# A change to a kernel

A Trainium2 kernel in Tile. Each change is traced through the code before it is run; then its result is given, and at the end why.

## The inputs

From the reference program:

~~~python
D_MODEL = 1024
BATCH = 1
SEQ = 1024
DEPTH = 1
GRID_W = 64
N_HEADS = 8
HEAD_DIM = 64
ATTN_WIDTH = N_HEADS * HEAD_DIM
CONV_WIDTH = D_MODEL // 2
CONV_K = 3
WIN_ROWS_MAX = 8
WIN_COLS = 16
Q_COL_BLOCK = 16
KEY_COL_SPAN = 32
D_FF = 4 * D_MODEL
EPS = 1e-6
NEG_INF = -1e30
PROJ_SPLITS = [ATTN_WIDTH, ATTN_WIDTH, ATTN_WIDTH, CONV_WIDTH, CONV_WIDTH, CONV_WIDTH, D_MODEL]
PROJ_WIDTH = 3 * ATTN_WIDTH + 3 * CONV_WIDTH + 2 * D_MODEL
kernel_name = "hybrid_natten2d_shortconv_gated_encoder"
_drawn_inputs = setup_inputs
def setup_inputs(seed: int = 0) -> dict:
    key = jax.random.key(seed)
    ks = jax.random.split(key, 16)
    f32 = jnp.float32
    def nrm(k, shape, scale):
        return jax.random.normal(k, shape, f32) * scale
    return {
        "x": nrm(ks[0], (BATCH, SEQ, D_MODEL), 1.0),
        "norm1_g": 1.0 + nrm(ks[1], (DEPTH, D_MODEL), 0.02),
        "w_in": nrm(ks[2], (DEPTH, D_MODEL, PROJ_WIDTH), D_MODEL ** -0.5),
        "q_norm_g": 1.0 + nrm(ks[3], (DEPTH, HEAD_DIM), 0.02),
        "k_norm_g": 1.0 + nrm(ks[4], (DEPTH, HEAD_DIM), 0.02),
        "rpb": nrm(ks[5], (DEPTH, N_HEADS, 2 * WIN_ROWS_MAX - 1, 2 * WIN_COLS - 1), 0.5),
        "conv_w": nrm(ks[6], (DEPTH, CONV_K, CONV_WIDTH), CONV_K ** -0.5),
        "w_attn_branch": nrm(ks[7], (DEPTH, ATTN_WIDTH, D_MODEL), ATTN_WIDTH ** -0.5),
        "w_conv_branch": nrm(ks[8], (DEPTH, CONV_WIDTH, D_MODEL), CONV_WIDTH ** -0.5),
        "w_o": nrm(ks[9], (DEPTH, D_MODEL, D_MODEL), D_MODEL ** -0.5),
        "norm2_g": 1.0 + nrm(ks[10], (DEPTH, D_MODEL), 0.02),
        "w_mlp_in": nrm(ks[11], (DEPTH, D_MODEL, D_FF), D_MODEL ** -0.5),
        "w_mlp_out": nrm(ks[12], (DEPTH, D_FF, D_MODEL), D_FF ** -0.5),
    }
def setup_inputs(seed=0):
    import zlib
    import numpy as np
    out = dict(_drawn_inputs(seed))
    spreads = {}
    factors = {'norm1_g': 2.842, 'q_norm_g': 22.906, 'k_norm_g': 28.354, 'norm2_g': 12.19, 'rpb': 34.065}
    for name, (base, spread) in spreads.items():
        noise = np.random.default_rng([zlib.crc32(name.encode()), seed]).standard_normal(out[name].shape)
        drawn = base * np.exp(spread * noise) if base else spread * noise
        out[name] = __import__('jax').numpy.asarray(drawn.astype(out[name].dtype))
    for name, factor in factors.items():
        out[name] = (out[name] * factor).astype(out[name].dtype)
    return out
~~~

## The kernel

This version passes the check below. Parts that the changes do not touch are left out, as marked.

~~~python
from contextlib import ExitStack
from itertools import islice
import numpy as np
import concourse.bass as bass
import concourse.tile as tile
from concourse import mybir
from concourse._compat import with_exitstack
F32 = mybir.dt.float32
F16 = mybir.dt.float16
BF16 = mybir.dt.bfloat16
I32 = mybir.dt.int32
AF = mybir.ActivationFunctionType
OP = mybir.AluOpType
AX = mybir.AxisListType.X
D = 1024
S = 1024
H = 8
HD = 64
FF = 4096
EPS = 1e-6
NEG = -1e30
EXP = 0x7F800000
def plan():
    def block(w, groups, per=2, tiles=8, first=0):
        return [(w, first + k, per, groups) for k in range(0, tiles, per)]
    p = [(("V", j), block("w_in", [(1024 + 256 * j, 256)], 4)) for j in range(2)]
    p += [(("Q", 0), block("w_in", [(0, 512)])), (("K", 0), block("w_in", [(512, 512)]))]
    p += [(("C", j), block("w_in", [(c + 128 * j, 128) for c in (2048, 2560, 1536)])) for j in range(4)]
    branch = lambda j: [((k, j), block(w, [(256 * j, 256)], 4, 4)) for k, w in (("A", "w_a"), ("B", "w_b"))]
    for n in range(8):
        p.append((("S" if n else "G", n), block("w_in", [(3072 + 128 * n, 128), (4096 + 128 * n, 128)], 4)))
# ... lines 32 to 34 left out
    for q in range(16):
        p.append((("1", q), block("w_1", [(128 * q, 128), (2048 + 128 * q, 128)], 4)))
    for s in range(4):
        p.append((("2", s), [("w_2", 4 * s + k, 2, [(c, 512)]) for c in (0, 512) for k in (0, 2)]))
        p.append((("X", s), [("w_2", 16 + 4 * s + k, 2, [(c, 512)]) for c in (0, 512) for k in (0, 2)]))
    return p
@with_exitstack
def encoder_block(ctx: ExitStack, tc: tile.TileContext, x, weights, cols, gqk, rel, masks, out):
    nc = tc.nc
    V, A, G, T, SP = nc.vector, nc.scalar, nc.gpsimd, nc.tensor, nc.sync
    base = ctx.enter_context(tc.tile_pool(name="base", bufs=1))
    rawp = ctx.enter_context(tc.tile_pool(name="rawp", bufs=5))
    wsp = ctx.enter_context(tc.tile_pool(name="wsp", bufs=2))
    dram = ctx.enter_context(tc.tile_pool(name="dram", bufs=1, space=bass.MemoryType.DRAM))
    psum = ctx.enter_context(tc.tile_pool(name="psum", bufs=2, space=bass.MemoryType.PSUM))
    ctx.enter_context(tc.manual_schedule())
    banks = {"d": 3, "s": 3, "o": 2}
    def bank(tag):
        return psum.tile([128, 512], F32, name="ps_" + tag, tag=tag, bufs=banks[tag])
    def bank16(tag):
        return psum.tile([128, 1024], F16, name="ps16_" + tag, tag=tag, bufs=banks[tag])
    rc = [0]
# ... lines 57 to 65 stand in the diff
            assert kind != "keep"
            a[1] = a[0]
        a[1] += n
        return slice(a[1] - n, a[1])
    def keep(n=1):
        return cols_of("keep", n)
    def tmp(n=1):
        return cols_of("tmp", n)
    def at(c, i, n=1):
        return slice(c.start + i, c.start + i + n)
    def mul(a, b, out=None):
        out = out or tmp(a.stop - a.start)
        V.tensor_tensor(sc[:, out], sc[:, a], sc[:, b], op=OP.mult)
        return out
    def pow2(mx, top, s, inv, floor=True, more=0):
# ... lines 81 to 88 left out
    fg, bg = [], []
# ... lines 90 to 95 left out
    def step(n=1):
        for _ in range(n):
            for g in list(fg):
                if not advance(g):
                    fg.remove(g)
    def tick(n=1):
        for _ in range(n):
            i = 0
            while i < len(bg):
                r = advance(bg[i])
                if not r:
                    bg.pop(i)
                elif r == WAIT and side[0]:
                    i += 1
                else:
                    break
# ... lines 112 to 115 left out
    def fill():
        i = 0
        while i < len(bg):
            r = advance(bg[i])
            if not r:
                bg.pop(i)
# ... lines 122 to 128 left out
    def drain():
        while fg:
            step()
    def flush():
        forced[0] = True
        while bg:
            tick()
            step()
        forced[0] = False
    late, units, forced, side = [], [0], [False], [False]
    work = [0]
    def apart(mark, n=3, of=units):
        while of[0] < mark + n and not forced[0]:
            yield WAIT
    def built(*chs):
        forced[0] = True
        while not all(ch.split for ch in chs):
            tick()
            step()
        forced[0] = False
    ones, turn = base.tile([128, 132], BF16, name="ones"), [0]
# ... lines 150 to 153 left out
    def all_sum(a, out, bk, floor, lag=1):
        T.matmul(bk[:, 0:1], ones[:, 0:128], a, start=True, stop=True)
        yield
        yield from apart(units[0], lag)
        V.tensor_scalar(sc[:, out], bk[:, 0:1], floor, None, op0=OP.max)
        yield
    def unit(mms, post=None, steps=0, ticks=0):
        for ps, l, r, a, b in mms:
            T.matmul(ps, l, r, start=a, stop=b)
        units[0] += 1
        work[0] += len(mms) * mms[0][0].shape[-1]
        settle()
        if post:
            late.append(post)
        for i in range(max(steps, ticks)):
            if i < steps:
                step()
            if i < ticks:
                tick()
    def settle():
        while late:
            late.pop(0)()
    wpool = {"ws": wsp}
    loads, loaded, done, vhome, held, limit = [], [0], [0], [], [0], [10 ** 6]
    def load_into(t, ch, p):
        m = ch.widths[p][0] * ch.widths[p][1]
        n = m // (1 + (ch.half == 0 and p == 1))
        for o in range(0, m, n):
            SP.dma_start(t[:, o:o + n], bass.AP(tensor=weights.tensor, offset=weights.offset + ch.offs[p] + o,
                                                ap=[[m, 128], [1, n]]))
    def load_upto(n):
        while loaded[0] < min(n - held[0], limit[0], len(loads)):
# ... lines 186 to 189 left out
            ch.raw.append(t)
    class Chunk:
        def __init__(self, kind, widths, tag, rows, half, more):
            self.kind, self.bank = kind, {"Q": "o", "K": "s", "C": "d"}.get(kind)
# ... lines 194 to 196 left out
            self.split = False
        def prep(self):
            n = len(self.widths)
            nk = sum(k for k, _ in self.widths)
            rm, a, b, s = (cols_of("prep", i) for i in (nk, 1, 1, 1))
            self.inv = keep()
            tot = sum(k * w for k, w in self.widths)
            if self.kind in "QKCG":
                self.parts = wsp.tile([128, 2, tot], F16, name="w16_ws", tag="ws")
                for p, (k, w) in enumerate(self.widths):
                    while len(self.raw) <= p:
                        yield WAIT
                    A.activation(self.parts[:, 1, :k * w].bitcast(BF16), self.raw[p][:, :k * w], AF.Square,
                                 accum_out=sc[:, at(rm, p)])
                    spend(0, 300 + k * w * 7 // 8)
                    yield
# ... lines 213 to 219 stand in the diff
                yield from self.largest(rm, a, b)
                yield from pow2(b, 14, s, self.inv, False, more=self.more)
            V.tensor_scalar(sc[:, rm], sc[:, self.rows], sc[:, s], None, op0=OP.mult)
            yield
            while done[0] < self.first or self.tag not in wpool:
                yield WAIT
            if self.kind not in "QKCG":
                self.parts = wpool[self.tag].tile([128, 2, tot], F16, name="w16_" + self.tag, tag=self.tag)
            f = o = 0
            todo = []
            for p, (k, w) in enumerate(self.widths):
                todo.append((p, [(i * w, w, rm.start + o + i) for i in range(k)], f))
                f += k * w
                o += k
            prev = None
            for it in todo + [None]:
                if prev:
                    p, parts, f = prev
                    for o, m, c in parts:
                        hi, lo = (self.parts[:, w, f + o:f + o + m] for w in range(2))
                        V.scalar_tensor_tensor(lo, self.raw[p][:, o:o + m], sc[:, c:c + 1], hi,
                                               op0=OP.mult, op1=OP.subtract)
# ... lines 242 to 244 left out
                if it:
                    p, parts, f = it
                    spend(0, sum(m * 7 // 8 + 120 for _, m, _ in parts))
                    for o, m, c in parts:
                        A.activation(self.parts[:, 0, f + o:f + o + m], self.raw[p][:, o:o + m], AF.Copy,
                                     scale=sc[:, c:c + 1])
                prev = it
                self.split = it is None
                yield
        def largest(self, rm, a, b):
            o = 0
            for p, (k, w) in enumerate(self.widths):
                while len(self.raw) <= p:
                    yield WAIT
                V.tensor_reduce(sc[:, at(rm, o, k)], self.raw[p][:, :k * w].rearrange("p (k w) -> p k w", k=k),
                                axis=AX, op=OP.max, apply_absolute_value=True)
# ... lines 261 to 263 left out
            while not self.ready:
                yield WAIT
            mul(rm, self.rows, rm)
            yield
            V.tensor_reduce(sc[:, a], sc[:, rm], axis=AX, op=OP.max, apply_absolute_value=True)
            c = ones_col()
            V.tensor_copy(c, sc[:, a])
            yield from apart(units[0], 3 if self.kind != "O" else 1 + (self is cO[1]))
            yield from all_sum(c, b, bank(self.bank) if self.bank else anybank(), 1e-30)
    def push(*chunks):
        for ch in chunks:
            bg.append(ch.prep())
    rowsA, rowsB, rowsM = keep(4), keep(4), keep(8)
    consts = keep(28)
    g1, g2, gm2 = at(consts, 0, 8), at(consts, 20, 8), keep()
    rows = {"A": lambda j: rowsA, "B": lambda j: rowsB, "O": lambda j: rowsM}
    chunks, offset = {}, 0
    for (kind, j), pieces in plan():
        ch = chunks[kind, j] = Chunk(kind, [(nk, sum(n for _, n in cs)) for _, _, nk, cs in pieces],
                                     {"A": "wa", "B": "wb"}.get(kind, "ws"), rows.get(kind, lambda j: g1)(j),
                                     j if kind == "V" else None, 9 if kind in "VQKCGS" else 0)
        ch.first = len(loads)
        for p, (k, w) in enumerate(ch.widths):
            ch.offs.append(offset)
            if kind != "X" and (kind, j) != ("1", 0) and (kind, j, p) != ("1", 1, 1):
                loads.append((ch, p))
            offset += 128 * k * w
    cG, cS = chunks["G", 0], {n: chunks["S", n] for n in range(1, 8)}
    cV, cConv, cA, cB, cO, c1, c2, c2x = ([chunks[k, j] for j in range(n)] for k, n in
                                              (("V", 2), ("C", 4), ("A", 4), ("B", 4), ("O", 2),
                                               ("1", 16), ("2", 4), ("X", 4)))
    cQ, cK = chunks["Q", 0], chunks["K", 0]
    cG.bank = cA[0].bank = cB[0].bank = "d"
    pqk, pln = ExitStack(), ExitStack()
    wqk = pqk.enter_context(tc.tile_pool(name="pqk", bufs=2, side="right"))
    w1p = pln.enter_context(tc.tile_pool(name="pln", bufs=2, side="right"))
    xt = base.tile([128, 8, D], F32, name="xt", tag="Q")
    u16 = base.tile([128, 4, 2, D], F16, name="u16", tag="K")
    def load_x(b):
        SP.dma_start(xt[:, b], x[b * 128:(b + 1) * 128, :])
    gq = wqk.tile([128, 2, HD], F32, name="gq", bufs=1)
# ... lines 305 to 311 stand in the diff
    load_upto(2)
    load_x(1)
    load_x(2)
    load_upto(4)
    for b in 6, 3, 7, 4:
        load_x(b)
    SP.dma_start(gq.rearrange("p a d -> p (a d)"), bass.AP(tensor=gqk.tensor, offset=gqk.offset,
                                                           ap=[[0, 128], [1, 2 * HD]]))
    idi = w1p.tile([128, 128], I32, name="idi", bufs=1)
    G.iota(idi, pattern=[[1, 128]], base=0, channel_multiplier=-1)
    identf = w1p.tile([128, 128], F32, name="identf", bufs=1)
    V.tensor_scalar(identf, idi, 0.0, None, op0=OP.is_equal)
    UT = base.tile([128, 2, 8, S], F16, name="uT", tag="U")
    VT = base.tile([128, 8, 2, 512], F16, name="vT", tag="V")
    def gain(g, top, s, inv):
        m = tmp()
        V.tensor_reduce(sc[:, m], g, axis=AX, op=OP.max, apply_absolute_value=True)
# ... lines 329 to 331 left out
        yield from pow2(m, top, s, inv, floor=False)
    def rstd(ss, n, y, top):
        k = ss.stop - ss.start
        v, q = tmp(k), tmp(k)
        V.tensor_scalar(sc[:, v], sc[:, ss], 4.0 ** -top / n, 4.0 ** -top * EPS, op0=OP.mult, op1=OP.add)
        A.activation(sc[:, q], sc[:, v], AF.Sqrt)
        yield
        V.reciprocal(sc[:, y], sc[:, q])
        yield
        V.scalar_tensor_tensor(sc[:, q], sc[:, y], -0.5, sc[:, y], op0=OP.mult, op1=OP.mult)
        yield
        mul(q, v, q)
        yield
        V.scalar_tensor_tensor(sc[:, y], sc[:, q], 1.5, sc[:, y], op0=OP.add, op1=OP.mult)
        yield
# ... lines 347 to 353 stand in the diff
        yield
        V.tensor_scalar(sci[:, ss], sci[:, ss], 1.0, float(1 << 23), op0=OP.mult, op1=OP.add)
        yield
        V.tensor_scalar(sci[:, ss], sci[:, ss], 1, EXP, op0=OP.logical_shift_right, op1=OP.bitwise_and)
        yield
        V.tensor_scalar(sci[:, s], sci[:, ss], -1.0, float((190 + top) << 23), op0=OP.mult, op1=OP.add)
        V.tensor_scalar(sci[:, inv], sci[:, ss], 1.0, float((64 - top - more) << 23), op0=OP.mult, op1=OP.add)
        yield
    def norm(xin, sq, u, y, pool):
        ss = tmp()
        A.activation(sq, xin, AF.Square, accum_out=sc[:, ss])
        yield
        yield from rpow(ss, D, y, 9)
        if pool:
            G.tensor_scalar(u[:, 0], xin, sc[:, y], 1.0, op0=OP.mult, op1=OP.mult)
        else:
            A.activation(u[:, 0], xin, AF.Copy, scale=sc[:, y])
        yield
        V.scalar_tensor_tensor(u[:, 1], xin, sc[:, y], u[:, 0], op0=OP.mult, op1=OP.subtract)
    def ln_turn(u16, b, dst):
        SP.dma_start_transpose(dst[:, :, :, b * 128:(b + 1) * 128].rearrange("p s k t -> p (s k) t"),
                               u16.rearrange("p s k -> p (s k)"))
    PASSES = ((0, 0), (0, 1), (1, 0))
    def group(ps, pairs):
        return [(ps, l, r, i == 0, i == len(pairs) - 1) for i, (l, r) in enumerate(pairs)]
    def tok_mms(ps, act, b, ch, nk, w, c, n=512):
        return group(ps, [(act(sa, k)[:, b * 128:(b + 1) * 128], ch.parts[:, sw, k * w + c:k * w + c + n])
                          for k in range(nk) for sa, sw in PASSES])
    def ch_mms(ps, act, half, ch, nk, w, c):
        return group(ps, [(ch.parts[:, sw, k * w + c:k * w + c + 128], act(sa, k)[:, half * 512:half * 512 + 512])
                          for k in range(nk) for sw, sa in PASSES])
    actU = lambda s, k: UT[:, s, k]
    sgq, isgq = keep(), keep()
    sq = w1p.tile([128, D], F32, name="sq", bufs=1)
    ys = keep(8)
# ... lines 389 to 424 stand in the diff
    def qk_gain():
        g = gq[:, 0]
# ... lines 427 to 432 stand in the diff
    def v_unit(b, ticks):
        ps = bank("ds"[ORDER.index(b) % 2])
        order = [(k, p) for k in range(8) for p in PASSES]
        if b == 2:
            order.sort(key=lambda o: o[1] == HL)
        def post():
            hi, lo = (VT[:, b, s] for s in range(2))
            A.activation(hi, ps, AF.Copy, scale=2.0 ** -20)
            V.scalar_tensor_tensor(lo, ps, 2.0 ** -20, hi, op0=OP.mult, op1=OP.subtract)
        unit(group(ps, [(UT[:, sa, k, b * 128:(b + 1) * 128], vhome[0][:, :, sw, k * 256:(k + 1) * 256])
                        for k, (sa, sw) in order]), post, 0, ticks)
    def v_begin(ch):
        ch.rm, ch.a, ch.b, ch.s = (cols_of("prep", i) for i in (8, 1, 1, 1))
        ch.inv = keep()
# ... lines 447 to 453 left out
    def v_part(ch, s, ks):
        for k in ks:
            p, o = k // 4, k % 4 * 256
            hi, lo = (ch.parts[:, w, k * 256:(k + 1) * 256] for w in range(2))
            raw, c = ch.raw[p][:, o:o + 256], sc[:, at(ch.rm, k)]
            if s == 0:
                A.activation(hi, raw, AF.Copy, scale=c)
            else:
                V.scalar_tensor_tensor(lo, raw, c, hi, op0=OP.mult, op1=OP.subtract)
# ... lines 463 to 467 left out
    def native_turn(b):
        pts = [bank("o") for _ in range(2)]
        for k in range(8):
            T.transpose(pts[k // 4][:, k % 4 * 128:k % 4 * 128 + 128], xt[:, b, k * 128:(k + 1) * 128], identf)
        for k in range(4 if b else 8):
            A.activation(xT[b][:, k], pts[k // 4][:, k % 4 * 128:k % 4 * 128 + 128], AF.Copy, scale=sc[:, at(g1, k)])
        if b:
            V.tensor_tensor(xT[b][:, 4:], pts[1].rearrange("p (k t) -> p k t", k=4),
                            sc[:, at(g1, 4, 4)][:, :, None].to_broadcast([128, 4, 128]), op=OP.mult)
    def native(b, j, ks):
        if (b, j) not in vps:
            vps[b, j] = bank("ds"[b])
# ... lines 480 to 482 left out
        if ks[-1] == 7:
            units[0] += 1
    def v_post(b, j, s):
        hi, lo = (VT[:, b, w, 256 * j:256 * j + 256] for w in range(2))
        if s == 0:
            raised[b, j] = tmp()
            V.scalar_tensor_tensor(sc[:, raised[b, j]], sc[:, at(ys, b)], 2.0 ** -20, sc[:, cV[j].s],
                                   op0=OP.mult, op1=OP.mult)
            A.activation(hi, vps[b, j][:, :256], AF.Copy, scale=sc[:, raised[b, j]])
        else:
            V.scalar_tensor_tensor(lo, vps[b, j][:, :256], sc[:, raised[b, j]], hi, op0=OP.mult, op1=OP.subtract)
    def largest(ch, k, n):
        V.tensor_reduce(sc[:, at(ch.rm, k, n)], ch.raw[k // 4][:, k % 4 * 256:(k % 4 + n) * 256].rearrange(
            "p (k w) -> p k w", k=n), axis=AX, op=OP.max, apply_absolute_value=True)
    def v_largest(ch):
        mul(ch.rm, g1, ch.rm)
        V.tensor_reduce(sc[:, ch.a], sc[:, ch.rm], axis=AX, op=OP.max, apply_absolute_value=True)
        ch.c = ones_col()
# ... lines 501 to 504 left out
    v0.sum, v1.sum = bank("d"), bank("s")
    vhome.append(wsp.tile([128, 2, 2, 2048], F16, name="w16_v", tag="ws"))
# ... lines 507 to 534 left out
    V.tensor_reduce(sc[:, gm2], sc[:, g1], axis=AX, op=OP.max, apply_absolute_value=True)
    mul(gm2, gm2, gm2)
# ... lines 537 to 549 left out
    push(cQ)
# ... lines 551 to 562 left out
    v_unit(2, 0)
    settle()
    for b in 4, 5:
        ln_step(b)
        turn_row(b)
    load_upto(done[0] + 5)
    sform_rows(2)
    sform_sums(2)
    tick(2)
    v_unit(6, 0)
    settle()
    tick()
    v_unit(3, 0)
    sform_rows(3)
    sform_sums(3)
    tick(2)
    v_unit(7, 1)
    for b in 0, 1:
# ... lines 581 to 592 stand in the diff
        m = wbias.tile([128, 2, 384], F32, name="biasm")
        return t, m
    def bias_make(t, m, e):
# ... lines 596 to 648 stand in the diff
            base2 = ctx.enter_context(tc.tile_pool(name="base2", bufs=1))
            BT = base2.tile([128, 2, 4, S], F16, name="bT", tag="B")
# ... lines 651 to 666 stand in the diff
    def conv_start(j):
        ch = cConv[j]
        ch.cwj = cols_of("prep", 3)
# ... lines 670 to 683 stand in the diff
    forced[0] = True
    tick(8)
    forced[0] = False
    pqk.close()
    p2 = ExitStack()
    w2p = p2.enter_context(tc.tile_pool(name="p2", bufs=2, reuse_waits="tile"))
    def perm(t, half=None):
        v = t.rearrange("p (r b c) -> p b r c", r=16, b=8)
        return v if half is None else v[:, 4 * half:4 * half + 4]
    def conv_post(j, g, half, ps, d):
        ch = cConv[j]
        p3 = ps.rearrange("p (b r c) -> p b r c", b=4, r=16)
        if g == 0:
            if half == 0:
                d["z"] = w2p.tile([128, S + 2], F32, name="z", bufs=1)
                G.memset(d["z"][:, 0:1], 0.0)
                G.memset(d["z"][:, S + 1:S + 2], 0.0)
            A.activation(perm(d["z"][:, 1:S + 1], half), p3, AF.Copy, scale=sc[:, ch.inv])
            spend(0, 600)
            return
        if g == 1:
            zn = perm(d["z"][:, 1:S + 1], half)
            V.tensor_tensor(zn, p3, zn, op=OP.mult)
            spend(620)
            if half == 1:
                d["cv"] = w2p.tile([128, S], F32, name="cv", bufs=1)
                conv_tail.append(conv_taps(ch, d))
            return
        while not d.get("taps"):
            yield
        cv = d["cv"]
        V.tensor_tensor(perm(cv, half), p3, perm(cv, half), op=OP.mult)
        spend(620)
        if half == 1:
            conv_tail.append(conv_split(j, cv))
    def conv_taps(ch, d):
        z, cv, c = d["z"], d["cv"], ch.cwj
        A.activation(cv, z[:, 0:S], AF.Copy, scale=sc[:, at(c, 0)])
# ... lines 722 to 724 left out
        V.scalar_tensor_tensor(cv, z[:, 1:S + 1], sc[:, at(c, 1)], cv, op0=OP.mult, op1=OP.add)
        spend(1200)
        yield
        G.tensor_scalar(z[:, 2:], z[:, 2:], sc[:, at(c, 2)], 1.0, op0=OP.mult, op1=OP.mult)
        yield
        for c in range(0, S, 256):
            G.tensor_tensor(cv[:, c:c + 256], cv[:, c:c + 256], z[:, c + 2:c + 258], op=OP.add)
# ... lines 732 to 734 left out
    def conv_split(j, cv):
        ch = cConv[j]
        m, s, inv = tmp(), tmp(), tmp()
        A.activation(BT[:, 1, j].bitcast(BF16), cv, AF.Square, accum_out=sc[:, m])
# ... lines 739 to 743 left out
        mul(inv, ch.inv, at(rowsB, j))
        G.tensor_scalar(cv, cv, sc[:, s], 1.0, op0=OP.mult, op1=OP.mult)
# ... lines 746 to 748 left out
        A.activation(bh, perm(cv), AF.Copy)
# ... lines 750 to 752 left out
        for b in range(0, 8, 2):
            G.tensor_tensor(bl[:, b:b + 2], pv[:, b:b + 2], bh[:, b:b + 2], op=OP.subtract)
    def conv_mms(first):
        for j in range(4):
# ... lines 757 to 759 left out
            if 0 < j < 3:
                push(cConv[j + 1])
            elif j == 3:
                side[0] = True
                push(cG, cA[0], cB[0])
            d = {}
            for g in range(3):
                for half in range(2):
                    if j == 0 and g == 0:
                        ps = first[half]
                    else:
                        ps = bank("d")
                        yield from ch_mms(ps, actU, half, cConv[j], 8, 384, 128 * g)
                    conv_q.append(conv_post(j, g, half, ps, d))
    conv_q, conv_live, conv_tail = [], [], []
    for k in range(4):
        V.tensor_scalar(sc[:, at(rowsA, k)], sc[:, cV[k // 2].inv], 2.0 ** 20, None, op0=OP.mult)
    for ch in cA:
        ch.ready = True
# ... lines 779 to 781 left out
    def conv_step(n):
        conv_live.extend(conv_q)
        conv_q.clear()
        while conv_live and not advance(conv_live[0]):
            conv_live.pop(0)
        for _ in range(n):
            if conv_tail and not advance(conv_tail[0]):
                conv_tail.pop(0)
# ... lines 790 to 795 left out
    def at_qk(s):
        p, i, e = steps[s]
        lo, nb = rng(i)
        ps = bank("s")
# ... lines 800 to 803 left out
    def at_max(s):
        p, i, e = steps[s]
        d = st[s]
        t, m = bias[p]
# ... lines 808 to 811 left out
        z = d["z"] = w2p.tile([128, 384], F32, name="sz", bufs=5)
        d["mx"] = tmp()
        V.tensor_tensor_reduce(z[:, :d["n"]], d["ps"][:, :d["n"]], bm, sc[:, cneg], 3.0e38, OP.add, OP.min,
                               accum_out=sc[:, d["mx"]])
    def at_exp(s):
        d = st[s]
        if s % 2 == 0:
            d["sums"] = tmp(2)
        d["sm"] = at(st[s - s % 2]["sums"], s % 2)
        z = d["z"][:, :d["n"]]
        A.activation(z, z, AF.Exp, scale=-1.0, bias=sc[:, d["mx"]], accum_out=sc[:, d["sm"]])
    def at_recip(s):
        r = tmp(2)
        V.reciprocal(sc[:, r], sc[:, st[s]["sums"]])
        V.tensor_scalar(sc[:, r], sc[:, r], 2.0 ** 14, None, op0=OP.mult)
        st[s]["r"], st[s + 1]["r"] = at(r, 0), at(r, 1)
    def at_hi(s):
        d = st[s]
        n, e = d["n"], s % 2
        P = d["P"] = w2p.tile([128, 1536], F16, name="P16", bufs=3) if e == 0 else st[s - 1]["P"]
        d["hi"], d["lo"] = (P[:, (2 * e + w) * n:(2 * e + w + 1) * n] for w in range(2))
        A.activation(d["hi"], d["z"][:, :n], AF.Copy, scale=sc[:, d["r"]])
    def at_lo(s):
        d = st[s]
        V.scalar_tensor_tensor(d["lo"], d["z"][:, :d["n"]], sc[:, d["r"]], d["hi"], op0=OP.mult, op1=OP.subtract)
    def at_turn(s):
        d = st[s]
        PT = d["PT"] = w2p.tile([128, 12, 128], F16, name="PT", bufs=6)
        SP.dma_start_transpose(PT[:, :4 * d["n"] // 128], d["P"][:, :4 * d["n"]])
    def at_pv(s):
        p, i, _ = steps[s]
        lo, nb = rng(i)
        if i % 4 == 0:
            obank[p, i // 4] = bank("o")
        O = obank[p, i // 4]
        seq = [(k, sp, sv) for k in range(nb) for sp, sv in PASSES]
        for n, (k, sp, sv) in enumerate(seq):
            for e in range(2):
                hd = (2 * p + e) * HD
                T.matmul(O[64 * e:64 * e + 64, (i % 4) * 128:(i % 4 + 1) * 128],
                         VT[:, lo + k, sv, hd:hd + HD], st[s]["PT"][:, (2 * e + sp) * nb + k],
# ... lines 853 to 855 left out
    def at_out(s, low):
        p, i, _ = steps[s]
        if i % 4 == 3:
# ... lines 859 to 861 left out
            if not low:
                A.activation(hi, O, AF.Copy, scale=2.0 ** -14)
                spend(0, 550)
            else:
                V.scalar_tensor_tensor(lo_, O, 2.0 ** -14, hi, op0=OP.mult, op1=OP.subtract)
                spend(620)
    conv = conv_mms(first)
    def emit(n):
        for ps, l, r, a, b in islice(conv, n):
            T.matmul(ps, l, r, start=a, stop=b)
    debt[:] = [0, 0]
    for k in range(N + 16):
        p, w = k // 16, k % 16
        if p < 3 and w == 3:
            bias[p + 1] = bias_load(p + 1)
        if p < 3 and w in (12, 14):
            bias_make(*bias[p + 1], (w - 12) // 2)
# ... lines 879 to 897 left out
        units[0] += 1
# ... lines 899 to 910 left out
    while conv_live or conv_tail or conv_q:
        debt[:] = [0, 0]
        conv_step(1)
    for ch in cB:
        ch.ready = True
# ... lines 916 to 918 left out
    p3 = ExitStack()
    wpool["wa"] = wpool["wb"] = p3.enter_context(tc.tile_pool(name="wab", bufs=2, reuse_waits="tile"))
    w3p = p3.enter_context(tc.tile_pool(name="p3", bufs=2, reuse_waits="tile"))
    M = (base.tile([128, 8, S], F16, name="mH", tag="K"), base.tile([128, 8, S], F16, name="mL", tag="V"))
    actA = lambda s, k: QD[:, k, 0, s]
    actB = lambda s, k: BT[:, s, k]
    s4T = w3p.tile([128, 2, 4, 512], F16, name="s4T", bufs=1)
# ... lines 926 to 929 left out
    def turn_s(i, f):
        for n in range(4):
            for s in range(2):
                SP.dma_start_transpose(FORM[f](s)[:, :, 128 * n:128 * n + 128], GS[:, n, (3, 0, 2, 1)[i], s])
    for i, f in ((1, 4), (2, 5), (3, 6)):
        turn_s(i, f)
    def sum_of(sm):
        b, a = cols_of("prep", 1), ones_col()
        V.tensor_reduce(sc[:, b], sc[:, sm], axis=AX, op=OP.add)
        V.tensor_copy(a, sc[:, b])
        return a, work[0]
    def scale_of(am, more, n=3):
        a, mark = am
        yield from apart(mark, n * 6144, work)
        b, s, inv = cols_of("prep", 1), cols_of("prep", 1), keep()
# ... lines 945 to 947 left out
    def rows_scaled(ch, g):
        for i in range(2):
            while len(ch.raw) <= i:
                yield WAIT
            for k in range(4):
                v = ch.raw[i].rearrange("p (n k c) -> p k n c", n=2, k=4)[:, k]
                A.activation(v, v, AF.Copy, scale=sc[:, at(g, 4 * i + k)])
            yield
    def forms_sum(ch, t, gap):
        sm = cols_of("prep", 2)
        for i in range(2):
            while len(ch.raw) <= i:
                yield WAIT
            A.activation(t[:, 2:4].rearrange("p a c -> p (a c)"), ch.raw[i], AF.Square, accum_out=sc[:, at(sm, i)])
            yield
        ch.r = [ch.raw[i].rearrange("p (n m) -> p n m", n=2) for i in range(2)]
        (w11, w12), (w21, w22) = ([r[:, 0], r[:, 1]] for r in ch.r)
        for o, a, b in ((0, w11, w12), (1, w12, w22), (2, t[:, 0], w22), (3, t[:, 2], w21)):
            G.tensor_tensor(t[:, o], a, b, op=OP.add)
        yield from apart(work[0], gap * 6144, work)
        ch.sum = sum_of(sm)
        yield
    def parts(todo, s, then):
        prev = None
        for n, it in enumerate(todo + [None]):
            if prev:
                o, w = prev
                V.scalar_tensor_tensor(o(1), w, sc[:, s], o(0), op0=OP.mult, op1=OP.subtract)
                then(n - 1)
            if it:
                o, w = it
                A.activation(o(0), w, AF.Copy, scale=sc[:, s])
            prev = it
            yield
    def forms_split(ch, t, s, P):
# ... lines 983 to 987 left out
        todo = [(0, 1, r[0][:, 0:1]), (1, 3, r[1]), (3, 5, t[:, 0:2]), (5, 7, t[:, 2:4])]
        yield from parts([((lambda i, a=a, b=b: P[:, a:b, i]), w) for a, b, w in todo], s, then)
    def prep_s(n):
        ch = cS[n]
        t = w3p.tile([128, 4, 512], F32, name="gsum", bufs=1)
        yield from rows_scaled(ch, g1)
        yield from forms_sum(ch, t, 2)
        s, ch.inv = yield from scale_of(ch.sum, 9, 2)
        while done[0] < ch.first:
            yield WAIT
        ch.P = wsp.tile([128, 7, 2, 512], F16, name="w16_s", tag="ws")
        yield from forms_split(ch, t, s, ch.P)
        ch.split = True
    SEVEN = {1: (0, 0), 6: (4, 5), 5: (2, 3), 4: (3, 6), 2: (1, 1), 7: (5, 4), 3: (6, 2)}
    def seven(P, act, c0, c1, posts, steps, ticks, order=(1, 6, 5, 4, 2, 7, 3)):
        ps = {}
        at_w = P if callable(P) else lambda w, i, k: P[:, w, i, k * 128:k * 128 + 128]
        for i in order:
            f, w = SEVEN[i]
            ps[i] = anybank()[:, c0:c1]
            post = posts.get(i)
            unit(group(ps[i], [(at_w(w, sw, k), act(f, sa, k)[:, c0:c1])
                               for k in range(4) for sw, sa in PASSES]),
                 post and (lambda post=post: post(ps)), steps, ticks)
    def m_split(n, m, s):
        A.activation(M[0][:, n], m, AF.Copy, scale=sc[:, s])
        yield
        V.scalar_tensor_tensor(M[1][:, n], m, sc[:, s], M[0][:, n], op0=OP.mult, op1=OP.subtract)
    def m_done(n, m):
        mx, s = tmp(), tmp()
        V.tensor_reduce(sc[:, mx], m, axis=AX, op=OP.max, apply_absolute_value=True)
        yield
        yield from pow2(mx, 14, s, at(rowsM, n))
        yield from m_split(n, m, s)
    def gate_units(n, tail=None):
        sg = w3p.tile([128, 4, 512], F32, name="sg")
        z = [sg[:, i] for i in range(4)]
        if n == 0:
            for g in range(2):
                for half in range(2):
                    ps = anybank()
                    unit(ch_mms(ps, actU, half, cG, 8, 256, 128 * g),
                         lambda ps=ps, g=g, half=half: A.activation(z[2 * half + g], ps, AF.Sigmoid,
                                                                    scale=sc[:, cG.inv]), 3, 4)
            return sg
        def post7(ps):
            V.tensor_tensor(z[2], ps[7], z[1], op=OP.add)
            V.tensor_tensor(z[1], ps[5], z[1], op=OP.subtract)
            V.tensor_tensor(z[3], ps[5], z[2], op=OP.subtract)
            V.tensor_tensor(z[2], ps[4], z[2], op=OP.add)
            if tail:
                A.activation(sg[:, 2:], sg[:, 2:], AF.Sigmoid, scale=sc[:, cS[n].inv])
                tail(sg, 1)
        def post3(ps):
            V.tensor_tensor(z[1], ps[3], z[1], op=OP.add)
            c = 2 if tail else 4
            A.activation(sg[:, :c], sg[:, :c], AF.Sigmoid, scale=sc[:, cS[n].inv])
            if tail:
                tail(sg, 0)
        seven(cS[n].P, actS, 0, 512, {
            1: lambda ps: A.activation(z[0], ps[1], AF.Copy),
# ... lines 1049 to 1052 left out
    def branch_units(n, post):
        j, cc = n // 2, (n % 2) * 128
        for g, act, ch in ((0, actA, cA[j]), (1, actB, cB[j])):
            built(ch)
            for half in range(2):
                ps = anybank()
                unit(ch_mms(ps, act, half, ch, 4, 256, cc),
                     lambda ps=ps, g=g, half=half, ch=ch: post(g, half, ps, sc[:, ch.inv]), 2, 4)
    for n in range(8):
# ... lines 1062 to 1066 left out
        if n < 7:
# ... lines 1068 to 1072 left out
            def post(g, half, ps, iv, sg=sg, m=m):
                t = sg[:, 2 * half + g]
                V.scalar_tensor_tensor(t, ps, iv, t, op0=OP.mult, op1=OP.mult)
                if g == 1:
                    V.tensor_tensor(m[:, half], sg[:, 2 * half], t, op=OP.add)
            branch_units(n, post)
            late.append(lambda n=n, mf=mf: fg.append(m_done(n, mf)))
        else:
# ... lines 1081 to 1085 left out
            drain()
# ... lines 1087 to 1117 left out
    drain()
# ... lines 1119 to 1122 left out
    w4p = p4.enter_context(tc.tile_pool(name="p4", bufs=2, reuse_waits="tile"))
# ... lines 1124 to 1143 left out
    def normal(b, y):
        A.activation(fv[0][:, 2 * (b // 4):2 * (b // 4) + 2].rearrange("p a t -> p (a t)"), X1[:, b], AF.Copy,
                     scale=sc[:, y])
# ... lines 1147 to 1157 left out
        if (n, part) not in ((1, 0), (2, 1)):
# ... lines 1159 to 1179 left out
        while i not in ready:
# ... lines 1181 to 1184 left out
        forced[0] = False
    P1 = {}
    def sums1(q):
        ch = c1[q]
# ... lines 1189 to 1200 left out
        ch = c1[q]
        s, ch.inv = yield from scale_of(ch.sum, 9, 1)
# ... lines 1203 to 1213 left out
        ch = c1[1]
        while not ch.raw:
            yield WAIT
        ch.raw = [ch.raw[0], r21]
# ... lines 1218 to 1222 left out
        ch.sum = sum_of(sm)
        yield
        s, ch.inv = yield from scale_of(ch.sum, 9, 1)
# ... lines 1226 to 1270 left out
    def proj(b, half, acts=None, mms=None):
        ps = anybank()
# ... lines 1273 to 1303 left out
    def sq(b, half=None):
# ... lines 1305 to 1310 left out
    def do(f, *a):
# ... lines 1312 to 1383 left out
        ps = {}
# ... lines 1385 to 1433 left out
    ORDER = ((0, "w11"), (4, "t2"), (1, "w21"), (5, "t3"), (2, "t1"), (3, "t4"), (6, "w22"))
# ... lines 1435 to 1466 left out
        sw, inv = yield from scale_of(sums, 0)
# ... lines 1468 to 1537 left out
    w5p = later["pool"] = p5.enter_context(tc.tile_pool(name="p5", bufs=1, reuse_waits="tile"))
# ... lines 1539 to 1561 left out
    for n in range(28):
# ... lines 1563 to 1565 left out
        inv = c2[s].inv
        for j in range(4):
            bk = anybank()
            for c, m in ((0, 256), (256, 256)) if n == 27 and j == 3 else ((0, 512),):
                ps = bk[:, c:c + m]
                def post(ps=ps, j=j, o=o, s=s, c=c, m=m, inv=inv):
                    if o in SUM:
                        t = acc[SUM[o]][:, j]
                        if s == 0:
                            A.activation(t, ps, AF.Copy, scale=sc[:, inv])
                        else:
                            V.scalar_tensor_tensor(t, ps, sc[:, inv], t, op0=OP.mult, op1=OP.add)
                        if s == 3:
                            fg.append(combine(j, o))
                        return
                    before = {2: 0, 4: 3, 5: 3, 6: 1}[o]
                    while s == 3 and (j, before) not in combined:
                        step()
                    for b, d in PLACE[o]:
                        t = X1[:, b + j, d + c:d + c + m]
                        V.scalar_tensor_tensor(t, ps, sc[:, inv], t, op0=OP.mult, op1=OP.add)
                    if s == 3:
                        b, d = PLACE[o][0]
                        r = (b + j) * 128
                        SP.dma_start(out[r:r + 128, d + c:d + c + m], X1[:, b + j, d + c:d + c + m])
# ... lines 1591 to 1646 left out
~~~

## The check

Each version is built for the chip and then run in the instruction-level simulator with its race detector on. The run must end, and the outputs must be finite and agree with the reference within bounds. A version can fail by a data race, a semaphore race, a deadlock, NaN or inf, wrong values, a read of memory that it has not written, or a refusal by the build. The simulator fills memory that was never written with NaN and refuses most reads of bytes that still belong to an earlier tile. Tile gives a tile its slot at its first write; tiles of one tag take their slots in the order in which the code first writes them, while other ready work may be reordered; a deadlock over slots is found when the kernel is built.

## Change 1, to the kernel above

~~~diff
--- before.py
+++ after.py
@@ -57,9 +57,9 @@
     def anybank():
         rc[0] += 1
         return bank("dsodsods"[rc[0] % 8])
-    sc = base.tile([128, 516], F32, name="sc")
+    sc = base.tile([128, 540], F32, name="sc")
     sci = sc.bitcast(I32)
-    area = {"keep": [0, 0, 148], "prep": [148, 148, 244], "tmp": [244, 244, 516]}
+    area = {"keep": [0, 0, 172], "prep": [172, 172, 268], "tmp": [268, 268, 540]}
     def cols_of(kind, n):
         a = area[kind]
         if a[1] + n > a[2]:
@@ -213,7 +213,7 @@
                 V.tensor_reduce(sc[:, a], sc[:, at(rm, 0, n)], axis=AX, op=OP.add)
                 c = ones_col()
                 V.tensor_tensor(c, sc[:, a], sc[:, gm2], op=OP.mult)
-                yield from apart(units[0], 1 if self.kind == "Q" else 3)
+                yield from apart(units[0], {"Q": 1, "K": 2}.get(self.kind, 3))
                 yield from all_sum(c, b, bank(self.bank) if self.bank else anybank(), 1e-36, int(self.kind != "Q"))
                 yield from pow2_half(b, 14, s, self.inv, more=self.more)
             else:
@@ -305,7 +305,7 @@
     warm = keep()
     V.memset(sc[:, warm], 1.0)
     A.activation(sc[:, warm], sc[:, warm], AF.Square)
-    minus_half = keep()
+    minus_half = keep(8)
     G.memset(sc[:, minus_half], -0.5)
     load_x(0)
     SP.dma_start(sc[:, consts], cols)
@@ -347,7 +347,7 @@
     def rpow(ss, n, y, top):
         v = tmp()
         G.tensor_scalar(sc[:, v], sc[:, ss], 4.0 ** -top / n, 4.0 ** -top * EPS, op0=OP.mult, op1=OP.add)
-        G.tensor_tensor(sc[:, y], sc[:, v], sc[:, minus_half], op=OP.pow)
+        G.tensor_tensor(sc[:, y], sc[:, v], sc[:, at(minus_half, 0)], op=OP.pow)
         yield
     def pow2_half(ss, top, s, inv, more=0):
         V.tensor_scalar(sci[:, ss], sci[:, ss], EXP, None, op0=OP.bitwise_and)
@@ -389,36 +389,26 @@
     ORDER, BYPOOL = (2, 6, 3, 7, 4, 5, 0, 1), (4, 5)
     ln = [norm(xt[:, b], sq, u16[:, ORDER.index(b) % 4], at(ys, b), b in BYPOOL) for b in range(8)]
     GS = dram.tile([128, 4, 4, 2, 512], F16, name="gs")
-    turned, formed = set(), [0]
-    SFORM = ((9, 0, 0), (9, 2, 1), (10, 1, 0), (10, 3, 1), (11, 0, 1), (12, 1, 1))
+    turned = set()
     def sform_rows(n):
         assert n in turned and n + 4 in turned
         for b in (n, n + 4):
             A.activation(xt[:, b], xt[:, b], AF.Copy, scale=sc[:, at(ys, b)])
-    def sform_sums(n):
+    def sform_sums(n, part=range(4)):
         z = [xt[:, b, c:c + 512] for b in (n, n + 4) for c in (0, 512)]
-        for o, a, b, op in ((3, 2, 3, OP.subtract), (2, 0, 2, OP.subtract),
-                            (0, 3, 0, OP.subtract), (1, 1, 0, OP.add)):
+        for i in part:
+            o, a, b, op = ((3, 2, 3, OP.subtract), (2, 0, 2, OP.subtract),
+                           (0, 3, 0, OP.subtract), (1, 1, 0, OP.add))[i]
             G.tensor_tensor(z[o], z[a], z[b], op=op)
-    def sforms():
-        for mark, n, split in SFORM:
-            yield from apart(mark, 0)
-            pair = xt[:, n:n + 5:4]
-            if not split:
-                sform_rows(n)
-                sform_sums(n)
-                continue
-            v = wqk.tile([128, 4, 2, 512], F16, name="s16", bufs=3)
-            v4 = v.rearrange("p (b h) w c -> p b h w c", b=2)
-            f = pair.rearrange("p b (h c) -> p b h c", h=2)
-            A.activation(v4[:, :, :, 0], f, AF.Copy)
-            yield
-            V.tensor_tensor(v4[:, :, :, 1], f, v4[:, :, :, 0], op=OP.subtract)
-            fg.append(sform_store(n, v))
-    def sform_store(n, v):
-        yield from apart(units[0], 1)
-        A.dma_start(GS[:, n], v)
-        formed[0] += 1
+    halves = {}
+    def sform_split(n):
+        v = halves[n] = wqk.tile([128, 4, 2, 512], F16, name="s16", bufs=3)
+        v4 = v.rearrange("p (b h) w c -> p b h w c", b=2)
+        f = xt[:, n:n + 5:4].rearrange("p b (h c) -> p b h c", h=2)
+        A.activation(v4[:, :, :, 0], f, AF.Copy)
+        V.tensor_tensor(v4[:, :, :, 1], f, v4[:, :, :, 0], op=OP.subtract)
+    def sform_store(n):
+        SP.dma_start(GS[:, n], halves.pop(n))
     def ln_step(b, n=1):
         for _ in range(n):
             advance(ln[b])
@@ -427,6 +417,8 @@
         V.tensor_tensor(g, g, gq[:, 1], op=OP.mult)
         yield
         yield from gain(g, 11, sgq, isgq)
+        V.tensor_scalar(g, g, sc[:, sgq], None, op0=OP.mult)
+        yield
     def turn_row(b):
         ln_turn(u16[:, ORDER.index(b) % 4], b, UT)
         turned.add(b)
@@ -581,12 +573,18 @@
         ln_step(b, 2)
         turn_row(b)
     fg.append(qk_gain())
-    fg.append(sforms())
-    for b in 4, 5:
-        v_unit(b, 11)
-        step(3)
+    v_unit(4, 11)
+    step(3)
+    sform_rows(0)
+    sform_sums(0)
+    sform_split(2)
+    v_unit(5, 11)
+    step(3)
     settle()
     flush()
+    sform_split(3)
+    sform_store(2)
+    drain()
     def bias_load(p):
         t = wbias.tile([128, 2, 3, 128], F32, name="bias")
         SP.dma_start(t.rearrange("p e b k -> p (e b k)"), rel[p])
@@ -596,53 +594,80 @@
         te = t[:, e].rearrange("p b k -> p (b k)")
         V.scalar_tensor_tensor(te, te, sc[:, cinv], mk[:, 0], op0=OP.mult, op1=OP.add)
         G.tensor_tensor(m[:, e], te, mk[:, 1], op=OP.add)
-    def qk_vec(ps, inv, kind, res):
-        qs = wqk.tile([128, 512], F32, name="qs", bufs=3)
-        sq = wqk.tile([128, 512], F32, name="sq", bufs=1)
-        A.activation(qs, ps, AF.Copy, scale=sc[:, inv])
-        A.activation(sq, qs, AF.Square)
-        yield
-        ss, y = tmp(8), tmp(8)
-        V.tensor_reduce(sc[:, ss], sq.rearrange("p (h d) -> p h d", h=8), axis=AX, op=OP.add)
-        yield
-        yield from rstd(ss, HD, y, 12 if kind == "q" else 0)
-        if kind == "k":
-            V.tensor_scalar(sc[:, y], sc[:, y], sc[:, sgq], None, op0=OP.mult)
-            yield
-        q3 = qs.rearrange("p (h d) -> p h d", h=8)
-        V.tensor_tensor(q3, q3, sc[:, y][:, :, None].to_broadcast([128, 8, HD]), op=OP.mult)
-        yield
-        if kind == "k":
+    blocks, guard = {}, {}
+    todo = [("q", b) for b in ORDER] + [("k", b) for b in range(8)]
+    def qk_guard(kind, inv):
+        e, i = keep(), tmp()
+        V.reciprocal(sc[:, i], sc[:, inv])
+        mul(i, i, i)
+        V.tensor_scalar(sc[:, e], sc[:, i], 4.0 ** -TOP[kind] * EPS, 1e38, op0=OP.mult, op1=OP.min)
+        guard[kind] = e
+    TOP = {"q": 12, "k": 0}
+    def qk_square(n, ps):
+        kind, b = todo[n]
+        d = blocks[n] = {"ps": ps, "r": 2 if kind == "q" else 1}
+        d["sq"] = wqk.tile([128, 512], F32, name="sq", bufs=2)
+        A.activation(d["sq"], ps, AF.Square)
+    def qk_sum(n):
+        d = blocks[n]
+        d["ss"], d["y"] = tmp(8), tmp(8)
+        V.tensor_reduce(sc[:, d["ss"]], d["sq"].rearrange("p (h d) -> p h d", h=8), axis=AX, op=OP.add)
+    def qk_power(n):
+        d, kind = blocks[n], todo[n][0]
+        G.tensor_scalar(sc[:, d["ss"]], sc[:, d["ss"]], 4.0 ** -TOP[kind] / HD, sc[:, guard[kind]],
+                        op0=OP.mult, op1=OP.add)
+        G.tensor_tensor(sc[:, d["y"]], sc[:, d["ss"]], sc[:, minus_half], op=OP.pow)
+    def qk_norm(n):
+        d = blocks[n]
+        qs = wqk.tile([128, 512], F32, name="qs", bufs=2)
+        q3, p3 = (v.rearrange("p (h d) -> p h d", h=8) for v in (qs, d["ps"]))
+        V.tensor_tensor(q3, p3, sc[:, d["y"]][:, :, None].to_broadcast([128, 8, HD]), op=OP.mult)
+        if todo[n][0] == "k":
             V.tensor_tensor(q3, q3, gq[:, 0][:, None, :].to_broadcast([128, 8, HD]), op=OP.mult)
-        r = 2 if kind == "q" else 1
-        t = wqk.tile([128, 8, 2, r, HD], F16, name=kind + "16", tag="q16")
-        q4 = q3[:, :, None, :].to_broadcast([128, 8, r, HD])
-        A.activation(t[:, :, 0], q4, AF.Copy)
-        yield
-        V.tensor_tensor(t[:, :, 1], q4, t[:, :, 0], op=OP.subtract)
-        res.append(t)
-    q16 = {}
-    todo = [("q", b) for b in ORDER] + [("k", b) for b in range(8)]
-    def finish_qk(n):
+        d["q4"] = q3[:, :, None, :].to_broadcast([128, 8, d["r"], HD])
+    def qk_high(n):
+        d = blocks[n]
+        d["t"] = wqk.tile([128, 8, 2, d["r"], HD], F16, name=todo[n][0] + "16",
+                          **({"tag": "q16"} if n % 5 < 2 else {"tag": "s16", "bufs": 3}))
+        A.activation(d["t"][:, :, 0], d["q4"], AF.Copy)
+    def qk_low(n):
+        d = blocks[n]
+        V.tensor_tensor(d["t"][:, :, 1], d["q4"], d["t"][:, :, 0], op=OP.subtract)
+    def qk_turn(n):
         kind, b = todo[n]
-        while not q16[n]:
-            step()
         dst = QD.rearrange("p a e w t -> p (a e w) t") if kind == "q" else KD
-        SP.dma_start_transpose(dst[:, :, b * 128:(b + 1) * 128], q16.pop(n)[0].rearrange("p h w r d -> p (h w r d)"))
+        SP.dma_start_transpose(dst[:, :, b * 128:(b + 1) * 128], blocks.pop(n)["t"].rearrange("p h w r d -> p (h w r d)"))
+    def qk_chain(n, ps):
+        qk_square(n, ps)
+        if n:
+            qk_high(n - 1)
+        qk_sum(n)
+        qk_power(n)
+        if n:
+            qk_low(n - 1)
+        qk_norm(n)
+    ticks = (0, 2, 4, 0, 4, 8, 6, 6, 2, 2, 3, 4, 4, 5, 5, 5)
+    qk_guard("q", cQ.inv)
     for n, (kind, b) in enumerate(todo):
-        ch = cQ if kind == "q" else cK
-        if n % 8 == 0:
-            push(cK if kind == "q" else cConv[0])
-        ps = bank("do"[n % 2])
-        q16[n] = []
-        def post(ps=ps, kind=kind, n=n, ch=ch):
-            fg.append(qk_vec(ps, ch.inv, kind, q16[n]))
-        unit(tok_mms(ps, actU, b, ch, 8, 512, 0), post, 4, 6 if 4 < n < 8 else 3)
+        if n == 8:
+            push(cConv[0])
+            qk_guard("k", cK.inv)
+        ps = bank("dsodsods"[n % 8])
+        unit(tok_mms(ps, actU, b, cQ if kind == "q" else cK, 8, 512, 0), lambda n=n, ps=ps: qk_chain(n, ps), 0, 0)
+        if n == 0:
+            sform_rows(1)
+            sform_store(3)
+            sform_split(0)
+            sform_sums(1, (0, 1))
+            push(cK)
+        if n == 1:
+            sform_store(0)
+            sform_sums(1, (2, 3))
         if n == 3:
-            forced[0] = True
-            while formed[0] < 4:
-                step()
-            forced[0] = False
+            sform_split(1)
+        tick(ticks[n])
+        if n == 5:
+            sform_store(1)
             QD = base.tile([128, 4, 2, 2, S], F16, name="qD", tag="Q")
             KD = base.tile([128, 8, S], F16, name="kD", tag="K")
             pln.close()
@@ -651,16 +676,17 @@
             pbias = ExitStack()
             wbias = pbias.enter_context(tc.tile_pool(name="pbias", bufs=2, reuse_waits="tile"))
             mk = wbias.tile([128, 2, 384], BF16, name="mk", bufs=1)
-            SP.dma_start(mk, masks)
             cneg, cinv = keep(), keep()
             V.tensor_scalar(sc[:, cneg], sc[:, isgq], -(2.0 ** -15), None, op0=OP.mult)
             V.tensor_scalar(sc[:, cinv], sc[:, sgq], 2.0 ** 15, None, op0=OP.mult)
+        for m in (0, 1, 2, 3) if n == 5 else (n - 2,) if n > 5 else ():
+            qk_turn(m)
+        if n == 6:
+            SP.dma_start(mk, masks)
             bias = {0: bias_load(0)}
-        if n >= 3:
-            finish_qk(n - 3)
-        if n in (5, 6):
-            bias_make(*bias[0], n - 5)
-        if n % 8 == 7:
+        if n in (9, 10):
+            bias_make(*bias[0], n - 9)
+        if n == 7:
             flush()
     settle()
     conv_ready = {}
@@ -670,14 +696,14 @@
         V.tensor_scalar(sc[:, ch.cwj], sc[:, at(consts, 8 + 3 * j, 3)], sc[:, ch.inv], None, op0=OP.mult)
     conv_start(0)
     push(cConv[1])
-    first = [bank("o"), bank("o")]
+    first = [bank("o"), bank("s")]
     for half in range(2):
         unit(ch_mms(first[half], actU, half, cConv[0], 8, 384, 0), None, 8, 4)
-        finish_qk(13 + half)
-    while not q16[15]:
-        step()
-    settle()
-    finish_qk(15)
+        if half == 0:
+            qk_high(15)
+            qk_low(15)
+            qk_turn(14)
+            qk_turn(15)
     A.activation(sc[:, warm], sc[:, warm], AF.Exp)
     settle()
     drain()
~~~

### Trace

1. The hunks, in order.
 - `sc` grows from 516 to 540 columns, with "keep" at 172, "prep" at 96 and "tmp" at 272.
 - `prep`: the gap before the sum becomes 1 for Q, 2 for K and 3 otherwise.
 - `minus_half` has 8 columns, and `rpow` uses its first.
 - The `sforms` generator becomes direct calls `sform_rows/sums/split/store`. The s16 tiles are kept in `halves`, and the store moves to `SP`.
 - `qk_gain` multiplies `g` by `sgq`.
 - `qk_vec` and `finish_qk` become `qk_chain`, `qk_turn` and `qk_guard`. Tags q16 (2) and s16 (3) are shared, `sq` gets 2 slots and `qs` gets 2.
 - The q/k loop uses banks `"dsodsods"[n % 8]`, a `ticks` table, and `if n == 7: flush()` in place of `if n % 8 == 7`.
 - `first` is banks "o" and "s", and the last turns fall between the two conv units.

2. Columns. "keep" gains 7 for `minus_half` and 2 for the guards, which is 9 against 24 added. "prep" is still 268-172 = 96 and "tmp" 540-268 = 272, as before. Closed.

3. Arithmetic of the new chain. Does dropping `inv` keep q the same? With raw p = q/inv, the sum is ss/inv², and the guard is 4^-TOP·EPS/inv². So y = inv·(old y) and p·y equals the old product. `qk_guard("q", cQ.inv)` stands after `flush()`, so `inv` is written. `qk_guard("k", cK.inv)` runs at n = 8, after the flush at n = 7. For k, `sgq` now sits in `gq[:, 0]`, multiplied by `qk_gain`, which `drain()` completes before the loop. The values hold. GpSimd sees only SBUF columns (`ss`, `y`, `guard`, `minus_half`), and PSUM is read by `A.activation` and by one input of `V.tensor_tensor`; the Trainium skill's PSUM page bars GpSimd from PSUM and allows VectorE one PSUM input.

4. Order of the chain. `unit` calls `settle()` before `late.append(post)`, so `qk_chain(n)` is emitted inside unit n+1, after its matmuls. At n = 5, after the unit, chains 0 to 4 are out and `qk_high`/`qk_low` exist for 0 to 3. `qk_turn` takes (0, 1, 2, 3), which is right. At n = 6 chain 5 has made tile 4, and turn 4 follows. At n = 15 turn 13 follows chain 14. The final `settle()` runs chain 15 (tile 14), and then `qk_high(15)`, `qk_low(15)` and turns 14 and 15. Every index exists when popped.

5. Slots of s16. The first writes are split(2), split(3), split(0), split(1), then tiles 2, 3, 4, 7 and so on. split(1) at n = 3 needs split(2), stored before the loop. Tile 2 (in unit 4) needs split(3), stored at n = 0. Tile 3 (unit 5) needs split(0), stored at n = 1. Tile 4 (unit 6) needs split(1), stored at n = 5. Tile 7 follows the turn of tile 2 at n = 5. For q16, tile 5 is written in unit 7, after turn 0. Each release is emitted ahead of the write that needs it, so there is no cycle here.

6. `xt` and QD. QD takes tag "Q" at n = 5, after split(1), the last reader of `xt`, at n = 3. `sform_rows(0)` asserts that 0 and 4 are turned; the loop just above turned 0 and 1, and 4 was turned earlier. The parts (0, 1) and (2, 3) of `sform_sums(1)` keep the order of the four operations. Closed.

7. The removed flush. Formerly `n % 8 == 7` also flushed at n = 15, which finished `cConv[0].prep`, pushed at n = 8. Now nothing forces it before `conv_start(0)` and the first `ch_mms(first[half], actU, half, cConv[0], ...)`. Do the ticks alone finish it? For n = 8 to 15 the table gives 2, 2, 3, 4, 4, 5, 5, 5. bg holds only `cConv[0]`, since cK ended in the flush. `block("w_in", three groups)` with per 2 and 8 tiles gives four pieces of (2, 384). A WAIT breaks out of `tick`'s inner loop when `side[0]` is False, so a WAIT uses up its tick.

8. By hand, writing u(n) for `units[0]` after unit n, and assuming that raw is always loaded, which is the fastest case.
 - n = 8: 2 ticks, squares of pieces 0 and 1.
 - n = 9: 2 ticks, squares of pieces 2 and 3.
 - n = 10: first tick does the reduce and the `ones_col` product, then `apart(u(10), 3)`. All 3 ticks end in WAIT.
 - n = 11, 12: u is u(10)+1 and +2, so all 8 ticks are WAIT.
 - n = 13: u(10)+3 opens. Tick 1 does the `all_sum` matmul. Ticks 2 to 5 wait in `apart(units[0], 1)`, since lag is `int(self.kind != "Q")` = 1.
 - n = 14: tick 1 does the max with `floor`. Ticks 2 to 5 are the four yields of `pow2_half`, so `s` and `inv` are written at tick 5.
 - n = 15: tick 1 scales `rm`. Tick 2 writes high of piece 0. Tick 3 writes low 0 and high 1, tick 4 low 1 and high 2, tick 5 low 2 and high 3.
 The sixth advance, with `it` None, which writes low 3 and sets `split`, does not come.

9. Is anything between there and the matmuls able to advance bg? `settle()` runs only chain 15, which ticks nothing. `conv_start(0)` needs `ch.inv`, which is there. `push(cConv[1])` only appends. `unit(ch_mms(first[0], ...), None, 8, 4)` emits all matmuls before its ticks, and no `built(cConv[0])` is called. Lines 242 to 244 are left out; they lie inside the `prev` branch of the same loop, and a further yield there could only delay. `advance` is also left out, and is taken as one resumption per call.

10. What the matmuls read. `ch_mms` runs k = 0 to 7 over `PASSES`, and the pass (1, 0) takes `ch.parts[:, 1, k * 384 : k * 384 + 128]`. For k = 6 and 7 that is columns 2304 to 2431 and 2688 to 2815. Low of piece 3 covers 2304 to 3071, which is not yet emitted. The squares wrote only `self.parts[:, 1, :k * w]`, columns 0 to 767. So those columns of this `ws` tile have no writer ahead of the read: they hold either fill or an earlier chunk's bytes. Since Tile takes dependencies from code order, the later write would be ordered after the read, not before it.

11. Remaining places. PSUM: each unit's bank is released by its chain one unit later, and `cConv[0]` takes one "d" bank at n = 13, within 3. `first` uses "o" and "s", and neither needs an unemitted release. `bias_make` at n = 9 and 10 follows the load at n = 6.

12. Weighing. The slot order, scaling and turns hold up. The certain fault is step 10's read, met on every schedule because it is fixed by emission order, and slower loads would only widen the gap. The doubt lies in the unseen `advance`. The forecast is a refused read of never-written or stale bytes of `cConv[0].parts` in the first conv unit.

Verdict before the run: it reads memory that it has not written, or goes out of bounds (chance of passing: 10 in 100).

### Result

The version read memory that it had not written, or went out of bounds.

~~~text
RuntimeError: Attempt to read data for sbuf tensor w16_ws_932 (id: 69) accessed memory that's potentially conflicting with
  - w16_ws_339 (line 205, id: 26)
~~~

## Trying a fix

Step 10 found it: `w16_ws_932` (id 69) is likely `cConv[0].parts`, and `w16_ws_339` (line 205, id 26) the older "ws" tile in that slot, likely `cQ`'s. The repair must finish the split before the first conv matmul; `built(cConv[0])` does so without restoring the flush.

~~~diff
--- before.py
+++ after.py
@@ -695,4 +695,5 @@
         ch.cwj = cols_of("prep", 3)
         V.tensor_scalar(sc[:, ch.cwj], sc[:, at(consts, 8 + 3 * j, 3)], sc[:, ch.inv], None, op0=OP.mult)
+    built(cConv[0])
     conv_start(0)
     push(cConv[1])
~~~

`built` advances the preparation until `split` is set, which follows the low half of piece 3, so every column of `parts` has a writer ahead of the matmuls. The finished generator still needs one resumption, but `tick` pops it and goes on to `cConv[1]` in the same tick. No column, bank or slot is added. The left-out loading lines, and a second fault in the new s16 order, are the remaining risks. Chance of passing: 85 in 100.

The patched version passed the check.

The run confirms that `built(cConv[0])` closes the refused read and that no second fault shows in the simulator; the patched version was not run on a chip. It cures the fault: the last low write now comes before the matmuls that read it. Which chunks own the two tiles is inferred.

## Why change 1 failed

The rule comes from the check's text: most reads of bytes that still belong to an earlier tile are refused. Tile takes its dependencies from code order, so a write emitted after the matmuls cannot supply them.

Before the change, `if n % 8 == 7:` ran `flush()` at n = 15 until `bg` was empty, which put the whole split ahead of these matmuls.

On a chip (not run) those matmuls would take an older tile's bytes, likely Q's residuals, as the convolution's low weights. The values would be wrong by an amount that nothing here measures.

The trace in hindsight. The forecast was right, by the right cause. Steps 7 and 8 decided it, with the dropped flush and the tick count; both recount the same, as do the columns of step 10.

Step 10 left open whether the bytes were fill or an earlier chunk's; the message says an earlier tile's. Step 9 rested on the left-out `advance` and three left-out lines in the split loop. The failure agrees with its reading but does not prove the count tick by tick. The patched version shares the rest of the change, so the slot order, guards and turns of steps 3 to 6 hold in the simulator.

To carry over. When a change narrows or drops a forced flush of a background generator, count the generator's remaining advances against the ticks left, waits included, up to the first consumer that does not itself wait for the result.
